# A change to a kernel

A Trainium2 kernel in raw Bass. Each change is traced through the code before it is run; then its result is given, and at the end why.

## The inputs

From the reference program:

~~~python
D_MODEL = 1024
BATCH = 1
SEQ = 512
DEPTH = 2
BLOCK_Q = 128
EPS = 1e-6
NEG_INF = -1e30
ROPE_THETA = 10000.0
MLA_HEADS = 8
MLA_Q_RANK = 256
MLA_KV_RANK = 128
MLA_NOPE = 64
MLA_ROPE = 32
MLA_QK = MLA_NOPE + MLA_ROPE
MLA_V = 64
SB_HEADS = 8
SB_DIM = 64
SB_WIDTH = SB_HEADS * SB_DIM
FOX_HEADS = 16
FOX_DIM = 64
FOX_WIDTH = FOX_HEADS * FOX_DIM
D_FF = ((8 * D_MODEL // 3 + 255) // 256) * 256
EVEN_IN = MLA_Q_RANK + MLA_KV_RANK + MLA_ROPE + 3 * SB_WIDTH
EVEN_OUT = MLA_HEADS * MLA_V + SB_WIDTH
ODD_IN = 3 * FOX_WIDTH + FOX_HEADS
ODD_OUT = FOX_WIDTH
DEPTH_2 = 1
N_MEM = 256
MLSTM_HEADS = 4
MLSTM_HEAD_DIM = D_MODEL // MLSTM_HEADS
MLSTM_DIM = MLSTM_HEADS * MLSTM_HEAD_DIM
MLSTM_CHUNK = 128
CONV_WIDTH = 4
SGU_GROUPS = 8
SGU_GROUP_DIM = D_MODEL // SGU_GROUPS
SGU_DIM = SGU_GROUPS * SGU_GROUP_DIM
SGU_CHUNK = 128
N_BRANCH = 2
IN_WIDTHS = (2 * MLSTM_DIM, MLSTM_DIM, MLSTM_DIM, MLSTM_HEADS, MLSTM_HEADS, SGU_DIM, SGU_DIM, N_BRANCH * D_MODEL)
def setup_inputs(seed=0):
    out = dict(first_inputs(seed))
    for name, value in second_inputs(seed + 1).items():
        if name != "x":
            out[name + "_2"] = value
    return out
def setup_inputs(seed=0):
    import zlib
    import numpy as np
    out = dict(_drawn_inputs(seed))
    spreads = {}
    factors = {'l0_mla_q_a_norm': 3.482,
     'l0_mla_q_norm': 2.677,
     'l0_mla_k_norm': 2.927,
     'norm_mix_g_2': 4.083,
     'b_gate_2': 8.0,
     'conv_b_2': 35.214,
     'mh_norm_g_2': 8.0,
     'sgu_norm_g_2': 5.923,
     'b_s_2': 5.2,
     'norm_x_g_2': 8.0,
     'norm_mem_g_2': 8.0,
     'norm_moe_g_2': 3.078,
     'b_rg_2': 29.988,
     'b_re_2': 19.912,
     'norm_f_g_2': 7.947}
    for name, (base, spread) in spreads.items():
        noise = np.random.default_rng([zlib.crc32(name.encode()), seed]).standard_normal(out[name].shape)
        drawn = base * np.exp(spread * noise) if base else spread * noise
        out[name] = __import__('jax').numpy.asarray(drawn.astype(out[name].dtype))
    for name, factor in factors.items():
        out[name] = (out[name] * factor).astype(out[name].dtype)
    return out
~~~

## The kernel

This version passes the check below. Parts that the changes do not touch are left out, as marked.

~~~python
from contextlib import ExitStack
import numpy as np
import concourse.bass as bass
from concourse import mybir
F32 = mybir.dt.float32
I32 = mybir.dt.int32
F32R = mybir.dt.float32r
U32 = mybir.dt.uint32
ALU = mybir.AluOpType
ACT = mybir.ActivationFunctionType
AX = mybir.AxisListType.X
P = 128
S = 512
# ... lines 14 to 62 left out
    def wait(self, n=None):
# ... lines 64 to 71 left out
def kernel_body(nc, I, out):
# ... lines 73 to 79 left out
    with ctx:
# ... lines 81 to 84 left out
        ident = sb("ident", [P, P])
        tri = sb("tri", [P, P])
        ones = sb("ones", [P, P])
        maskz = sb("maskz", [P, S])
# ... lines 89 to 144 left out
        ps = ctx.enter_context(nc.psum_tensor("ps", [P, NBANK, BANK], F32))
# ... lines 146 to 246 left out
        def high(eng, p):
            raw, full, w, _ = pieces[p]
# ... lines 249 to 255 left out
        def low(dve, p):
            raw, _, w, _ = pieces[p]
            dve.wait_ge(w_hi, p + 1)
            dve.tensor_tensor(w.l, raw, w.high_f, ALU.subtract).then_inc(w_lo, 1)
        class Quarters:
            def __init__(self):
                self.l0 = use(w_lq, 3)
            def high(self, act, p, q):
                raw, full, w, _ = pieces[p]
# ... lines 265 to 270 left out
            def low(self, dve, p, q):
                raw, _, w, _ = pieces[p]
# ... lines 273 to 333 left out
        class Norm:
# ... lines 335 to 366 left out
            def sums_dve(self, dve, gr, g):
                dve.wait_ge(n_col, self.st0 + 1)
                dve.tensor_scalar(rx[:, :], ps[:, gr.bank(g), 0:NT], 1.0 / D, EPS, ALU.mult, ALU.add).then_inc(n_var, 1)
                if self.row:
                    dve.wait_ge(n_rx, self.st0 + 1)
                    dve.tensor_tensor(sq_row.rearrange("p (t s) -> p t s", t=NT),
                                      ident[:, :].rearrange("p (o s) -> p o s", o=1).to_broadcast([P, NT, P]),
# ... lines 374 to 409 left out
        class Thin(Cols):
# ... lines 411 to 421 left out
            def turn_pe(self, pe, rows):
                pe.wait_ge(t_ev, self.c0 + 1)
                self.gr.wait_free(pe, self.g0 + 1)
                for t in range(NT):
                    m = pe.transpose(self.turned(t), rows[:, t * P:t * P + P], ident[0:self.n, 0:self.n])
# ... lines 427 to 435 left out
        def plain_stage(jobs, gr, norm, norm_job, norm_g, split, meet=True):
            order = [job for job, _, _, _ in jobs]
            normed = [n for n, (_, _, _, kind) in enumerate(jobs) if kind]
# ... lines 439 to 475 left out
        def out_stage(src, wts, gain, row=True, before=None, ready=None, low_at=A0 + 4096, low_rows=False):
# ... lines 477 to 491 left out
            def pe(pe, ch):
                for g in range(8):
# ... lines 494 to 497 left out
                    for j in range(4):
                        m = pe.transpose(ps[:, g, j * P:j * P + P],
                                         src[:, t, (4 * h + j) * P:(4 * h + j + 1) * P], ident[:, :])
# ... lines 501 to 572 left out
        def ffn(norm, before, wg, wu, wd, gain, row=True):
# ... lines 574 to 598 left out
            split = Split([job for job, _, _ in jobs], before)
# ... lines 600 to 684 left out
        class Attention:
# ... lines 686 to 711 left out
            def pe_preps(self, pe, v):
                for n, (at, _, blocks, _, _) in enumerate(self.preps):
                    if at == v:
# ... lines 715 to 718 left out
                        for t, b in enumerate(blocks):
                            m = pe.transpose(ps[0:b.shape[1], self.prep_bank, t * P:t * P + P], b, ident[:, :])
# ... lines 721 to 731 left out
            def pe_turn(self, pe, u, v):
                npt = len(self.pt_banks)
                if 0 <= u < self.units:
# ... lines 735 to 737 left out
                    if self.shared:
                        pe.wait_ge(s_pre, self.pre0 + sum(at <= v for at, _, _, _, _ in self.preps))
                    for j in range(self.length(u) // P):
                        m = pe.transpose(self.turned(u, j * P, j * P + P), self.Pb[:, u % 4, j * P:j * P + P],
                                         ident[:, :])
# ... lines 743 to 757 left out
            def act_preps(self, act, v):
                for n, (at, done, _, d, gain) in enumerate(self.preps):
# ... lines 760 to 797 left out
            def dve(self, dve, ch, v):
                units, mlstm, length = self.units, self.mlstm, self.length
                last = 4 <= v < units + 4 and len(self.vb) > 1
                if v < units:
# ... lines 802 to 804 left out
                    if mlstm:
# ... lines 806 to 808 left out
                        ch(dve.tensor_tensor_reduce(self.E[:, v % 4, 0:L], ps[:, 7, 0:L], maskz[:, S - L:S], 1.0, -3e38,
# ... lines 810 to 813 left out
                    else:
                        dve.wait_ge(s_sc, self.sc0 + v + 1)
                        if length is causal:
                            ch.mark(dve.tensor_tensor_reduce(bank, bank, maskz[:, S - L:S], 1.0, -3e38,
# ... lines 818 to 853 left out
        class Columns(Attention):
# ... lines 855 to 872 left out
            def pe_turn(self, pe, u):
                if 0 <= u < self.units:
# ... lines 875 to 877 left out
                    for j in range(self.length(u) // P):
                        m = pe.transpose(self.turned(u, j * P, j * P + P), self.Pb[:, u % 4, j * P:j * P + P],
                                         ident[:, :])
# ... lines 881 to 893 left out
            def peak(self, dve, ch, v, bank, m1):
                ch(dve.tensor_tensor_reduce(bank, bank, maskz[:, S - self.length(v):S], 1.0, -3e38,
# ... lines 896 to 997 left out
        def consts_po(po, ch):
            for m, val in ((ident, 0.0), (tri, 1.0), (ones, 1.0), (maskz, 0.0), (nhalf, -0.5)):
# ... lines 1000 to 1003 left out
            ch.mark(po.affine_select(out=ident[:, :], in_=ident[:, :], compare_op=ALU.not_equal, fill=1.0,
# ... lines 1005 to 1007 left out
            ch.mark(po.affine_select(out=maskz[:, S - P:S], in_=maskz[:, S - P:S], compare_op=ALU.is_ge, fill=NEG,
# ... lines 1009 to 1071 left out
        if on(1):
# ... lines 1073 to 1116 left out
            def l0_pe(pe, ch):
                pe.wait_ge(c_id, 1)
                pe.wait_ge(cst, 16 * NROW)
                pe.transpose(ps[0:P, gc.bank(0), 0:64], crow[0:64, 0:P], ident[0:64, 0:64]).then_inc(c_gn, 1)
                def turn_x(k):
                    pe.wait_ge(x_at[k // 2], 16)
                    gx.wait_free(pe, k)
                    for t in range(NT):
                        m = pe.transpose(ps[:, gx.bank(k), t * P:t * P + P], x_rows[:, t, k * P:k * P + P], ident[:, :])
# ... lines 1126 to 1130 left out
                def turn_rank(pe):
                    gr0.wait_free(pe, CC)
                    pe.wait_ge(c_row, 16 * (len(crows) - NROW + 1))
                    pe.transpose(ps[0:P, gr0.bank(CC), 0:95], crow[0:95, P:2 * P], ident[0:95, 0:95]).then_inc(c_gn, 1)
                    gr0.wait_taken(pe, 2)
                    gr0.wait_taken(pe, 3)
                    for j in range(3):
                        gr0.wait_free(pe, RT + j)
                        for t in range(NT):
                            m = pe.transpose(ps[:, gr0.bank(RT + j), t * P:t * P + P], cq0[:, t, j * P:j * P + P],
                                             ident[:, :])
# ... lines 1142 to 1361 left out
            def sb_turn(pe, u):
                if 0 <= u < U0:
# ... lines 1364 to 1366 left out
                    for j in range(causal(u) // P):
                        m = pe.transpose(ps[:, 5, j * P:j * P + P], Pb2[:, u % 4, j * P:j * P + P], ident[:, :])
# ... lines 1369 to 1432 left out
            def keep_going(pe, v, n):
                for _ in range(n if v < 4 else 0):
                    pe.matmul(ps[:, 5, :], ident[:, :], sbk[:, 0, :], start=True, stop=True)
# ... lines 1436 to 1482 left out
        nothing = maskz[:, 0:256].rearrange("p (o c) -> p o c", o=1).to_broadcast([P, 4, 256])
# ... lines 1484 to 1637 left out
        if on(5):
# ... lines 1639 to 1664 left out
            def mp_pe(pe, ch):
# ... lines 1666 to 1673 left out
                for t in range(NT):
                    m = pe.transpose(ps[0:LH, rows_mix.bank(23), t * P:t * P + P], FG[:, 1, t, 8:12], ident[:, :])
# ... lines 1676 to 1759 left out
            def exponents(pe, h):
                return pe.matmul(ps[:, 7, :], ident[0:LH, h:h + 1].to_broadcast([LH, P]), CTm[0:LH, :],
# ... lines 1762 to 1782 left out
            for (_, kind, _, _), g0 in zip(spec, at_group):
# ... lines 1784 to 1788 left out
            gj = [Rows(gr2, g0, low_x, NT, [(kpc(w[:, c0:c0 + 512]), 0)], 512)
                  for (c0, _, _, _), g0 in zip(spec, at_group)]
# ... lines 1791 to 1834 left out
            def mg_pe(pe, ch):
                for j, job in enumerate(gj):
                    job.pe(pe)
                    if j == OG:
                        pe.wait_ge(l_ws, 16)
                        for q in range(2):
                            gr2.wait_free(pe, WT + q)
                            for g in range(4):
                                m = pe.transpose(bank2(WT + q)[:, g * P:g * P + P], wsr[:, 4 * q + g, :], ident[:, :])
# ... lines 1844 to 1868 left out
            def mg_act(act, ch):
# ... lines 1870 to 1873 left out
                for j, (job, (_, kind, half, _)) in enumerate(zip(gj, spec)):
# ... lines 1875 to 1887 left out
                    if j == GB:
                        act.wait_ge(q_mr, 1)
                        for t in range(MT):
                            act.activation(diag[:, t, :], ident[:, :], ACT.Copy,
# ... lines 1892 to 1929 left out
            def mg_dve(dve, ch):
# ... lines 1931 to 1946 left out
                for j, (job, (_, kind, half, bcol)) in enumerate(zip(gj, spec)):
# ... lines 1948 to 2026 left out
        if on(6):
# ... lines 2028 to 2043 left out
            xsplit = Split([job for job, _, _, _ in jobs], split)
# ... lines 2045 to 2060 left out
        if on(7):
# ... lines 2062 to 2093 left out
            KEPT = [maskz[:, :], moe(1536, 512)]
            pick = [moe(5632 + t * P, P) for t in range(3)] + [rank1[:, :]]
            extra = early_work(2752, NE)
            before_e = early_work(2784, NE)
            shift = early_work(2816, NE)
            row0 = early_work(2848, NE)
            val = early_work(2880, 16)
            hits = early_work(2912, NOVER, NE)
            xn = moe(1920, NT, D)
            chosen = early_work(3392, NT, P)
            chosen_by_block = early_work(3392, 2 * NT, BL)
            first_rank = early_work(3904, NT, 2)
            rowu = sb("rowu", [P, 2 * NT], U32)
            rowg = sb("rowg", [P, 2 * NT], U32)
            rw = Weights([(kpc(I["w_rg_2"][0]), 0), (kpc(I["w_re_2"][0]), NGR)], KD, P, 1)
            split.w.append(rw)
            gt = Groups(8, "X")
            for g in range(8):
                gt.freed[g] = norm.freed if g == 1 else (None, 0)
            m_lt, m_lg, m_as, m_rk, m_e1, m_e2 = (sem(n) for n in ("m_lt", "m_lg", "m_as", "m_rk", "m_e1", "m_e2"))
            m_xt, m_id, m_is, m_sel = (sem(n) for n in ("m_xt", "m_id", "m_is", "m_sel"))
            y_tr, y_ev, m_lr, m_bc, m_sl = (sem(n) for n in ("y_tr", "y_ev", "m_lr", "m_bc", "m_sl"))
            m_fr, m_fe = sem("m_fr"), sem("m_fe")
            m_xn, m_row, m_done, m_sc = sem("m_xn"), sem("m_row"), sem("m_done"), sem("m_sc")
            m_xr = [sem("m_xr0"), sem("m_xr1")]
            m_gl, m_gs, m_ul, m_us, m_dn, m_hz = (sem(n) for n in ("m_gl", "m_gs", "m_ul", "m_us", "m_dn", "m_hz"))
            w_raw = w_moe + [sem(f"w_raw{i}") for i in range(NS, NR)]
            def b3(v, n):
                return v.rearrange("p (a o) -> p a o", o=1).to_broadcast([P, v.shape[1], n])
            def first_of(dve, ch, oh, vals, m, n, tmpv):
                ch(dve.tensor_reduce(m, vals, AX, ALU.max))
                ch(dve.tensor_tensor(oh, vals, b3(m, n), ALU.is_equal))
                ch(dve.tensor_tensor(oh, oh, desc[:, NE - n:NE].rearrange("p (o c) -> p o c", o=1
                                                                          ).to_broadcast([P, NT, n]), ALU.mult))
                ch(dve.tensor_reduce(tmpv, oh, AX, ALU.max))
                ch(dve.tensor_tensor(oh, oh, b3(tmpv, n), ALU.is_equal))
            order = [(0, 0), (0, 1)]
            for n in range(NB):
                order += [(n + 1, 0), (n + 1, 1), (n, 2)] if n + 1 < NB else [(n, 2)]
            for n in range(NB, NE + NOVER):
                order += [(n, j) for j in range(3)]
            place_of = {m: i for i, m in enumerate(order)}
            def piece(n, j, half):
                return 4 * n + 2 * j + half
            def rows_of(n):
                return n // 2 if n < NE else NE // 2 + n - NE
            def side_of(n):
                return n % 2 if n < NE else 0
            def raw_matrix(i):
                return raws[i % NR].rearrange("p (k c) -> p k c", c=(EF, EF, D)[order[i][1]])
            def split_of(p):
                w = raw_matrix(place_of[p // 4, p % 4 // 2])
                at = 2 * PIECE * (p % NPB)
                h = p % 2
                return w[:, 4 * h:4 * h + 4, :], Pair(*(area(PB, at + o, 4, EF, dt=F32R) for o in (0, PIECE)))
            def rows_pe(pe, t):
                for c in range(2):
                    for j in range(4):
                        to = ps[:, 2 + 2 * (t % 3) + c, j * P:j * P + P]
                        pe.matmul(to, late_x.h[:, 4 * c + j, t * P:t * P + P], identR[:, :], start=True, stop=False)
                        m = pe.matmul(to, late_x.l[:, 4 * c + j, t * P:t * P + P], identR[:, :], start=False, stop=True)
                m.then_inc(m_xt, 1)
            def router_pe(pe):
                def need(k):
                    if k == KD - 1:
                        norm.sums_pe(pe, gt, 1)
                    norm.need(pe)(k)
                rw.product(pe, lambda r, w, i, k: (w[:, i, :], late_x[:, k, :]), lambda r: ps[:, 0, :],
                           lambda r: gt.wait_free(pe, 0), need)
                pe.wait_ge(m_id, 1)
                for t in range(3):
                    gt.wait_free(pe, 2 + 2 * t)
                    gt.wait_free(pe, 3 + 2 * t)
                    rows_pe(pe, t)
                    if t == 0:
                        gt.wait_taken(pe, 1)
                        pe.wait_ge(m_lt, 1)
                        for c in range(NT):
                            m = pe.transpose(ps[:, 1, (NGR + NE) * c:(NGR + NE) * (c + 1)],
                                             LT[0:NGR + NE, c * P:c * P + P], ident[0:NGR + NE, 0:NGR + NE])
# ... lines 2174 to 2179 stand in the diff
                pe.matmul(ps[:, 0, 0:wide], tri[:, :], flat, start=True, stop=False)
# ... lines 2181 to 2187 stand in the diff
                    for t in range(NT):
# ... lines 2189 to 2195 stand in the diff
                    act.activation(XR[0][:, c * 512:c * 512 + 512], ps[:, 2 + c, :], ACT.Copy).then_inc(m_fe, 1)
            def router_act(act, ch):
                act.activation(identR[:, :], ident[:, :], ACT.Copy).then_inc(m_id, 1)
                split_high(act, 0)
                act.wait_ge(mm, rw.m0 + 1)
                norm.wait_col(act)
                for t in range(NT):
                    act.wait_ge(m_xt, t + 1)
                    b = 2 + 2 * (t % 3)
                    act.activation(xn[:, t, :].rearrange("p (b c) -> p b c", b=2), ps[:, b:b + 2, :], ACT.Copy,
                                   scale=rx[:, t:t + 1]).then_inc(m_xn, 1)
                split_high(act, 1)
                split_high(act, 2)
                act.wait_ge(m_e1, 1)
                ch(act.activation(T4, T4, ACT.Exp))
                act.activation(s1[:, 5, :], s1[:, 5, :], ACT.Exp).then_inc(m_e2, 1)
            def router_dve(dve, ch):
                norm.sums_dve(dve, gt, 1)
                dve.wait_ge(mm, rw.m0 + 1)
                dve.tensor_copy(LT[0:NGR + NE, :], ps[0:NGR + NE, 0, :]).then_inc(m_lt, 1)
                ch.mark(dve.memset(As[:, NT, :], 0.0))
                ch.mark(dve.tensor_scalar(row0, eidx[:, :], float(BL), -1.0, ALU.mult, ALU.add))
                dve.wait_ge(m_lg, 1)
                norm.wait_col(dve)
                for t in range(NT):
                    ch.mark(dve.scalar_tensor_tensor(out=LG[:, t, :],
                                                     in0=ps[:, 1, t * (NGR + NE):(t + 1) * (NGR + NE)],
                                                     scalar=rx[:, t:t + 1], in1=rbias[:, :],
                                                     op0=ALU.mult, op1=ALU.add))
                ch.wait()
                G, Ee = LG[:, :, 0:NGR], LG[:, :, NGR:NGR + NE]
                m1, m2, gm_, w_ = s1[:, 0, :], s1[:, 1, :], s1[:, 2, :], s1[:, 3, :]
                T1 = T32[:, 0:NT, :]
                first_of(dve, ch, GO, G, gm_, NGR, w_)
                ch.mark(dve.tensor_tensor(T4, G, b3(gm_, NGR), ALU.subtract))
                ch(dve.tensor_scalar(GO, GO, 1.0, 1e30, ALU.subtract, ALU.mult))
                Eg = Ee.rearrange("p t (g e) -> p t g e", e=EPG)
                for g in range(NGR):
                    ch.mark(dve.tensor_tensor(Eg[:, :, g, :], Eg[:, :, g, :],
                                              GO[:, :, g:g + 1].to_broadcast([P, NT, EPG]), ALU.add))
                ch.wait()
                first_of(dve, ch, A2[:, 0:NT, :], Ee, m1, NE, w_)
                ch(dve.scalar_tensor_tensor(out=T1, in0=A2[:, 0:NT, :], scalar=-2e30, in1=Ee,
                                            op0=ALU.mult, op1=ALU.add))
                first_of(dve, ch, A2[:, NT:2 * NT, :], T1, m2, NE, w_)
                dve.tensor_tensor(As[:, 0:NT, :], A2[:, 0:NT, :], A2[:, NT:2 * NT, :], ALU.add).then_inc(m_as, 1)
                dve.tensor_tensor(s1[:, 5, :], m2, m1, ALU.subtract).then_inc(m_e1, 1)
                split_low(dve, 0)
                dve.wait_ge(m_rk, 1)
                RK = ps[:, 0, 0:P].rearrange("p (t e) -> p t e", t=NT)
                ch(dve.tensor_tensor(first_rank, RK[:, :, 0:2], As[:, 0:NT, 0:2], ALU.mult))
                wide = [P, 2 * NT, BL]
                dve.tensor_tensor(chosen_by_block,
                                  rank1[:, 0:BL].rearrange("p (o s) -> p o s", o=1).to_broadcast(wide),
                                  first_rank.rearrange("p t b -> p (t b)").rearrange("p (a o) -> p a o", o=1
                                                                                    ).to_broadcast(wide),
                                  ALU.is_equal).then_inc(m_sel, 1)
                cnt = ps[:, 0, P:P + NE]
                magic = 1.5 * 2.0 ** 23
                ch(dve.tensor_scalar(extra, cnt, 1.0 / BL, -1.0 / BL - 0.5 + 0.5 / BL, ALU.mult, ALU.add))
                ch(dve.tensor_scalar(extra, extra, magic, magic, ALU.add, ALU.max))
                ch(dve.tensor_scalar(extra, extra, magic, None, ALU.subtract))
                ch(dve.tensor_tensor_scan(before_e, ones[:, 0:NE], extra, 0.0, ALU.mult, ALU.add))
                ch.mark(dve.tensor_tensor(ROW, RK, row0.rearrange("p (o e) -> p o e", o=1).to_broadcast([P, NT, NE]),
                                          ALU.add))
                ch(dve.tensor_tensor(shift, before_e, extra, ALU.subtract))
                ch(dve.tensor_tensor(shift, shift, eidx[:, :], ALU.subtract))
                ch(dve.tensor_scalar(shift, shift, float(BL), float((NE - 1) * BL), ALU.mult, ALU.add))
                ch(dve.scalar_tensor_tensor(out=T1, in0=RK, scalar=BL + 0.5,
                                            in1=shift.rearrange("p (o e) -> p o e", o=1).to_broadcast([P, NT, NE]),
                                            op0=ALU.is_gt, op1=ALU.mult))
                ch(dve.tensor_tensor(ROW, ROW, T1, ALU.add))
                for k in range(2):
                    ch.mark(dve.tensor_tensor(T32[:, NT * k:NT * k + NT, :], A2[:, NT * k:NT * k + NT, :], ROW,
                                              ALU.mult))
                ch.wait()
                ch(dve.tensor_reduce(rowi, T32, AX, ALU.add))
                dve.tensor_copy(rowu[:, :], rowi).then_inc(m_row, 1)
                split_low(dve, 1)
                dve.wait_ge(m_e2, 1)
# ... lines 2276 to 2289 left out
            def ex_po(po, ch):
                norm.root_po(po)
                for t in range(NT):
                    po.wait_ge(m_xn, t + 1)
# ... lines 2294 to 2313 left out
            def turn_rows(pe, m):
# ... lines 2315 to 2318 left out
                for half in range(2):
                    if m:
                        pe.wait_ge(m_gxl, 2 * (m - 1) + half + 1)
                    for j in range(4):
                        t = pe.transpose(ps[:, 2 + half, j * P:j * P + P],
                                         XR[m % 2].rearrange("p (s k) -> p k s", k=KD)[:, 4 * half + j, :], ident[:, :])
# ... lines 2325 to 2376 left out
            def turn(pe, n):
# ... lines 2378 to 2382 left out
                for j in range(4):
                    m = pe.transpose(ps[:, 1, j * P:j * P + P], HB.rearrange("p (s k) -> p k s", k=4)[:, j, :],
                                     ident[:, :])
# ... lines 2386 to 2415 left out
            def turn_back(pe, i):
                t, c = divmod(i, 2)
                pe.wait_ge(*((y_ev, i) if i else (m_done, 1)))
                for j in range(4):
                    m = pe.transpose(ps[:, 0, j * P:j * P + P], xT[:, 4 * c + j, t * P:t * P + P], ident[:, :])
# ... lines 2421 to 2426 left out
            def last_rows(dve, ch):
# ... lines 2428 to 2442 left out
                for t in range(NT):
                    m = dve.tensor_scalar(pick[t], ident[:, :], row_last[:, t:t + 1], None, ALU.mult)
# ... lines 2445 to 2692 left out
        def _(pe):
            run(pe, 0, phase)
        @block.scalar
        def _(act):
            run(act, 1, ach)
        @block.vector
        def _(dve):
            run(dve, 2, vch)
        @block.gpsimd
        def _(po):
            run(po, 3, pch)
        @block.sync
        def _(sp):
# ... lines 2706 to 2711 left out
            for c, (loads, kt, n, _) in enumerate(chunks):
# ... lines 2713 to 2799 left out
~~~

## The check

Each version is built for the chip and then run in the instruction-level simulator with its race detector on. The run must end, and the outputs must be finite and agree with the reference within bounds. A version can fail by a data race, a semaphore race, a deadlock, NaN or inf, wrong values, a read of memory that it has not written, or a refusal by the build. The simulator fills memory that was never written with NaN and refuses most reads of bytes that still belong to an earlier tile. The race detector takes semaphore waits and drains, with what follows from them, as order. Queue order serves between TensorE's matmuls and transposes, except in the row-tile case below; on another engine it does not order a compute instruction's write after an earlier compute instruction's read, whatever the distance. It also counts as data races, when nothing orders them, two engines on one PSUM bank and 32-partition quadrant, reads included; two matmuls from different row tiles of one tiling mode into one bank and quadrant; and two Pool instructions in which different Q7 cores both read or both write the same 16 partitions, the cores being counted from each operand's start partition. A wait on an engine's compute instruction covers its earlier compute instructions. Most reads of SBUF or PSUM bytes last written under another tensor's name are refused, padding included.

## Change 1, to the kernel above

~~~diff
--- before.py
+++ after.py
@@ -2174,6 +2174,7 @@
                         m.then_inc(m_lg, 1)
                 pe.wait_ge(m_xn, 1)
                 rows_pe(pe, 3)
+                keep_busy(pe, 2)
                 pe.wait_ge(m_as, 1)
                 flat = As.rearrange("p t e -> p (t e)")
                 wide = P + NE
@@ -2181,7 +2182,11 @@
                 for d in range(1, NT + 1):
                     m = pe.matmul(ps[:, 0, NE * d:wide], ones[:, :], flat[:, 0:wide - NE * d], start=False, stop=(d == NT))
                 m.then_inc(m_rk, 1)
+            def keep_busy(pe, n):
+                for _ in range(n):
+                    pe.matmul(ps[:, 7, :], ident[:, :], maskz[:, :], start=True, stop=True)
             def first_rows_pe(pe):
+                keep_busy(pe, 3)
                 pe.wait_ge(m_xn, NT)
                 pe.wait_ge(m_sel, 1)
                 for c in range(2):
@@ -2189,7 +2194,9 @@
                         m = pe.matmul(ps[:, 2 + c, :], chosen[:, t, :], xn[:, t, c * 512:c * 512 + 512],
                                       start=(t == 0), stop=(t == NT - 1))
                     m.then_inc(m_fr, 1)
+                keep_busy(pe, 0)
                 turn_rows(pe, 0)
+                keep_busy(pe, 0)
             def first_rows_act(act):
                 for c in range(2):
                     act.wait_ge(m_fr, c + 1)
~~~

### Trace

1. Hunks in order.
 - Hunk 1: `keep_busy(pe, 2)` is placed in `router_pe`, after `rows_pe(pe, 3)` and before `pe.wait_ge(m_as, 1)`. It adds two matmuls.
 - Hunk 2: defines `keep_busy`. Each call is n matmuls into `ps[:, 7, :]`, stationary `ident[:, :]`, moving `maskz[:, :]`, with start and stop set and no increment. `keep_busy(pe, 3)` is placed in `first_rows_pe` ahead of `pe.wait_ge(m_xn, NT)`.
 - Hunk 3: two calls with n = 0, after the `m_fr` loop and after `turn_rows(pe, 0)`.

2. Name and count. `keep_busy` is defined after `router_pe`'s body, but it is a closure name looked up when `router_pe` is called. The def sits beside the other stage functions; the line that calls `router_pe` is left out. The two n = 0 calls run `range(0)` and emit nothing, so hunk 3 changes no instruction.

3. Operand legality. `ident` is [128, 128] and `maskz` is [P, S] = [128, 512]. Their dtype is set by the left-out `sb` default. `ident` and `maskz` are both filled by `consts_po`. The output is 512 columns of fp32, or 2 KiB, exactly one bank, which fits the Trainium skill's PSUM page limit of one bank per matmul. The kernel already issues a similar matmul in `keep_going`: `pe.matmul(ps[:, 5, :], ident[:, :], sbk[:, 0, :], start=True, stop=True)`. The shapes are legal.

4. Who else owns bank 7 here? `rows_pe` writes `to = ps[:, 2 + 2 * (t % 3) + c, ...]`. By hand:
 - t = 0: banks 2, 3.
 - t = 1: banks 4, 5.
 - t = 2: banks 6, 7.
 - t = 3: t % 3 = 0, so banks 2, 3 again.
 Bank 7 thus holds the second half of block t = 2, columns 512 to 1023 of those rows. Each call ends with `m.then_inc(m_xt, 1)`.

5. Who reads bank 7, and when? In `router_act`, per t: `act.wait_ge(m_xt, t + 1)`, `b = 2 + 2 * (t % 3)`, then an activation from `ps[:, b:b + 2, :]` that does `.then_inc(m_xn, 1)`. For t = 2, b = 6, so ScalarE reads banks 6 and 7 after `m_xt` reaches 3. Completion of that read is `m_xn` = 3.

6. Is the new write held until `m_xn` reaches 3? The PE's stream is: rows for t = 0, 1, 2, then `pe.wait_ge(m_xn, 1)`, `rows_pe(pe, 3)`, and now `keep_busy(pe, 2)`. The wait of 1 covers only ScalarE's t = 0 activation, enough for reusing banks 2 and 3. Inside `rows_pe` there is no wait. So when the first `keep_busy` matmul issues, ScalarE's t = 1 and t = 2 activations may be unfinished.

7. Could some other wait give that order indirectly? Between `pe.wait_ge(m_xn, 1)` and `keep_busy(pe, 2)` there are only `rows_pe(pe, 3)` matmuls. The earlier waits, on `m_id`, `gt.wait_free`, `gt.wait_taken(pe, 1)` and `m_lt`, come before block t = 2's matmuls or concern other work; none can imply completion of a ScalarE read that itself waits for `m_xt` = 3, raised by those matmuls. No wait follows t = 2's `rows_pe` except `m_xn` >= 1. The write to bank 7 is therefore unordered against the ScalarE read of bank 7, all four quadrants included.

8. Does the second call fare better? `keep_busy(pe, 3)` comes after `pe.wait_ge(m_as, 1)`. That increment is VectorE's; the printed path to it waits on `mm`, `m_lg` and `norm.wait_col`, never on `m_xn`. It stands before `pe.wait_ge(m_xn, NT)`, the line that would have ordered it. The same conflict therefore remains possible there.

9. Consequence for values. If the matmul lands first, block t = 2's second half becomes `maskz`, and `xn` for it is wrong. The PSUM page of the Trainium skill also makes a TensorE write beside a ScalarE read of one bank and quadrant a collision error. Wrong values are possible on a schedule; the missing order exists on every schedule.

10. Another place: `KEPT = [maskz[:, :], ...]` reuses `maskz` as storage in this stage. Its writers are in left-out lines, so whether they come before or after the new reads is not shown. This remains open and does not alter the finding.

11. Weighing: the unordered write to `ps[:, 7, :]` in `router_pe` against the t = 2 activation's read of banks 6 and 7 is met first and does not depend on timing, since only `m_xn` >= 1 precedes it. The `first_rows_pe` call repeats it, and the `maskz` question is secondary. The forecast is a data race on PSUM bank 7.

Verdict before the run: it fails with a data race (chance of passing: 3 in 100).

### Result

The version failed with a data race.

~~~text
PsumBankConflict: PSUM bank conflict (core 0): Activation READ(ps) and the earlier PE WRITE(ps) both use PSUM bank 7, partitions 0-31, and nothing orders them: the earlier instruction is PE instruction #8573 and engine Activation is only synchronized with PE instructions through #8555.
Prior Instruction I-10396 :  PE Matmult out=[dt.float32@ps_set+3584:[[4096, 128], [1, 512]]] in=[dt.float32@maskz_set:[[512, 128], [1, 512]], dt.float32@ident_set:[[128, 128], [1, 128]]] start_tensor_calc=True stop_tensor_calc=True tile_size=(128, 128) tile_position=(0, 0) 
Current Instruction I-16326 : ACT Activation wait:S[m_xt]>=3 out=[dt.float32@area115_165_set+2048:[[4096, 128], [1, 1024]]] in=[dt.float32@ps_set+3072:[[4096, 128], [1, 1024]], 0, dt.float32@rx_set+2:[[4, 128], [1, 1]], 0] func=ActivationFunctionType.Copy  update:S[m_xn]++1
~~~

## Trying a fix

Steps 5 to 7 found it: PE #8573 is a `keep_busy` write to bank 7, and I-16326, waiting on `m_xt` >= 3, is the t = 2 read. PE needs `m_xn` >= 3 before its first filler; that also covers step 8's later call.

~~~diff
--- before.py
+++ after.py
@@ -2175,4 +2175,5 @@
                 pe.wait_ge(m_xn, 1)
                 rows_pe(pe, 3)
+                pe.wait_ge(m_xn, 3)
                 keep_busy(pe, 2)
                 pe.wait_ge(m_as, 1)
~~~

The third `m_xn` increment completes the ScalarE read of banks 6 and 7, so both sets of fillers then follow it. No cycle appears: that activation needs `m_xt` = 3, raised before the wait, and the fourth increment follows the third on ScalarE. The fillers still run before the `m_as` and `m_xn` >= NT waits. The remaining risk is an unordered left-out write to `maskz` through `KEPT`, or a left-out user of bank 7; passing is likely. Chance of passing: 85 in 100.

The patched version passed the check.

The pass confirms that `pe.wait_ge(m_xn, 3)` orders the fillers after the t = 2 read, and that neither `KEPT` nor another user of bank 7 raised a fault; the patched version was not run on a chip. It cures the fault with the order that bank 7 needs. All five filler matmuls stay; given up is any overlap of the fillers, and of the `m_rk` matmuls between the two sets, with ScalarE's t = 1 and t = 2 activations. `first_rows_pe` needs no wait of its own.

## Why change 1 failed

The deciding rule is the race detector's: a TensorE write and a ScalarE read in one PSUM bank and quadrant are a data race when nothing orders them; by the Trainium skill's PSUM page the two at once raise `PSUM_COLLISION`, and colliding reads mostly come back wrong. Before the change, `pe.wait_ge(m_xn, 1)` was enough, because `rows_pe(pe, 3)` goes back only to banks 2 and 3, and `first_rows_pe` began with `pe.wait_ge(m_xn, NT)`.

On a chip. A chip would be harmed where the timing allows (not run).

The trace in hindsight. The forecast was right, and steps 4 to 7 decided it. The message settles step 2's unseen call site, since the filler was issued.

Step 8's second site is the same fault and was not reported separately; in the patched version the one wait in `router_pe` also stands ahead of it. Step 10's doubt over `KEPT` rested on left-out lines; the patched version still reads `maskz` there, and the check accepts it. Step 9's values were not run.

To carry over. When a matmul is added that writes a PSUM bank and quadrant that a rotation also uses, find which block last filled them and check that the write is ordered after that block's reader, by a wait on it or by what follows from other waits. A wait for an earlier block's reader alone does not give that order.
